# A change to a kernel

A Trainium2 kernel in raw Bass. Each change is traced through the code before it is run; then its result is given, and at the end why.

## The inputs

From the reference program:

~~~python
D_MODEL = 1024
BATCH = 1
SEQ = 256
DEPTH = 1
HG_HEADS = 4
HG_KDIM = 128
HG_VDIM = 128
HG_KWIDTH = HG_HEADS * HG_KDIM
HG_WIDTH = HG_HEADS * HG_VDIM
DA_HEADS = 4
DA_HEAD_DIM = 64
DA_WIDTH = DA_HEADS * 2 * DA_HEAD_DIM
MIX_WIDTH = HG_WIDTH + DA_WIDTH
IN_SIZES = (HG_KWIDTH, HG_KWIDTH, HG_WIDTH, HG_WIDTH, DA_WIDTH, DA_WIDTH, DA_WIDTH)
IN_WIDTH = sum(IN_SIZES)
D_FF = -(-8 * D_MODEL // (3 * 256)) * 256
CHUNK = 64
Q_BLOCK = 128
EPS = 1e-6
N_MOD = 6
GLA_HEADS = 4
GLA_DK = 128
GLA_DV = 256
GLA_QK = GLA_HEADS * GLA_DK
GLA_V = GLA_HEADS * GLA_DV
GLA_GATE_RANK = 16
GLA_GATE_TEMP = 16.0
RET_HEADS = 4
RET_DK = 256
RET_DV = 512
RET_QK = RET_HEADS * RET_DK
RET_V = RET_HEADS * RET_DV
ROPE_BASE = 10000.0
IN_SPLITS = (GLA_QK, GLA_QK, GLA_V, GLA_V, GLA_GATE_RANK, RET_QK, RET_QK, RET_V, RET_V, D_MODEL, D_MODEL)
D_IN = sum(IN_SPLITS)
N_GROUPS = 4
EXPERTS_PER_GROUP = 8
N_EXPERTS = N_GROUPS * EXPERTS_PER_GROUP
TOP_K_IN_GROUP = 2
EXPERT_HIDDEN = 512
def setup_inputs(seed=0):
    out = dict(first_inputs(seed))
    for name, value in second_inputs(seed + 1).items():
        if name != "x":
            out[name + "_2"] = value
    return out
def setup_inputs(seed=0):
    import zlib
    import numpy as np
    out = dict(_drawn_inputs(seed))
    spreads = {}
    factors = {'hgrn_gnorm_w': 3.169,
     'diff_lambda_k1': 5.668,
     'diff_lambda_q2': 5.68,
     'diff_subln_w': 7.13,
     'norm2_w': 5.772,
     'gla_norm_w_2': 11.398,
     'ret_norm_w_2': 11.847,
     'router_group_b_2': 9.086,
     'norm_ffn_w_2': 3.438,
     'router_expert_b_2': 8.0}
    for name, (base, spread) in spreads.items():
        noise = np.random.default_rng([zlib.crc32(name.encode()), seed]).standard_normal(out[name].shape)
        drawn = base * np.exp(spread * noise) if base else spread * noise
        out[name] = __import__('jax').numpy.asarray(drawn.astype(out[name].dtype))
    for name, factor in factors.items():
        out[name] = (out[name] * factor).astype(out[name].dtype)
    return out
~~~

## The kernel

This version passes the check below. Parts that the changes do not touch are left out, as marked.

~~~python
import numpy as np
from contextlib import ExitStack
import concourse.bass as bass
from concourse import mybir
from concourse.alu_op_type import AluOpType as ALU
F32 = mybir.dt.float32
F32R = mybir.dt.float32r
I32 = mybir.dt.int32
U32 = mybir.dt.uint32
ACT = mybir.ActivationFunctionType
AXX = mybir.AxisListType.X
P = 128
T = 256
TT = T // P
D = 1024
KC = D // P
# ... lines 17 to 19 left out
LEVELS = [1, 2, 4, 8, 16, 32, 64, 128, 256]
FF = 2816
FFC = FF // P
NE, NGRP, EPG, HID = 32, 4, 8, 512
CAP = 64
NPAIR = NE // 2
RING = 6
UNITS = 3
UNIT = 1024
SLOT = KC * 256
ARENA = 23824
# ... lines 31 to 33 left out
ROWS = dict(b_ada=0, norm1=48, norm2=56, mixn=64, ffnn=72, fin1=80, lb0=88, lb1=92, gn=96,
# ... lines 35 to 39 left out
    def wait_ge(self, sem, value):
        if value > self.met.get(sem.num, 0):
            self.eng.wait_ge(sem, value)
            self.met[sem.num] = value
# ... lines 44 to 54 left out
        self.banks, self.freed = [], []
# ... lines 56 to 74 left out
def build(nc, a, out):
    ctx = ExitStack()
    with ctx:
        def sem(name):
            return ctx.enter_context(nc.semaphore(name))
        def sb(name, shape, dt=F32, ctx=ctx):
            return ctx.enter_context(nc.sbuf_tensor(name, shape, dt))
        arena = sb("arena", [P, ARENA])
# ... lines 83 to 85 left out
            def take(self, shape, dt=F32):
                n = int(np.prod(shape[1:]))
                v = arena[0:shape[0], self.at:self.at + n]
                self.at += n
                assert self.at <= ARENA, self.at
                if dt != F32:
                    v = v.bitcast(dt)
                if len(shape) == 3:
                    v = v.rearrange("p (a b) -> p a b", a=shape[1])
                elif len(shape) == 4:
                    v = v.rearrange("p (a b c) -> p a b c", a=shape[1], b=shape[2])
                return v
        base_slots = sb("weights", [P, RING, SLOT])
        ident = sb("ident", [P, P])
        ones = sb("ones", [P, P])
        pcol = sb("pcol", [P, P])
        hT = sb("hT", [P, KC, T])
        modc = sb("modc", [P, 48])
        scl = sb("scl", [P, 16])
        lamrow = sb("lamrow", [1, 4, 64])
        lams = sb("lams", [1, 8])
        chainm = sb("chainm", [P, HEADS * T])
        maskf = sb("masks", [P, (len(LEVELS) - 1) * P])
        masks = maskf[:, :].bitcast(U32).rearrange("p (l t) -> p l t", l=len(LEVELS) - 1)
# ... lines 110 to 119 stand in the diff
        XH = sb("XH", [P, KC, T], F32R, ctx=split_memory)
        XL = sb("XL", [P, KC, T], F32R, ctx=split_memory)
        WHL = sb("WHL", [P, UNITS, 2, UNIT], F32R, ctx=split_memory)
        bank = [ctx.enter_context(nc.psum_tensor(f"bank{i}", [P, 512], F32)) for i in range(8)]
        early = Region()
        prow = early.take([P, P])
        xtok = early.take([P, TT, D])
        crow = early.take([KC, P])
        xsq = early.take([P, TT, D])
# ... lines 129 to 132 left out
        hq, hk, hb = (b1.take([P, HEADS, T]) for _ in range(3))
# ... lines 134 to 181 left out
        gq, gk, gb = (b3.take([P, HEADS, T]) for _ in range(3))
# ... lines 183 to 186 left out
        GL = Gated(gated_sems, gated_base[1], Region(b3.at), gq, gk, gv, gb, 256, 1.0 / 16.0, oG)
        merged = Region(ARENA - KC * T).take([P, KC, T])
        mgb = Region(KC * T).take([P, KC, T])
        xtok2 = Region().take([P, TT, D])
# ... lines 191 to 200 left out
        posi = c32[:, :, :].rearrange("p k q -> p (k q)").bitcast(I32)
        theta = small[:, 88:89]
        assert b4.at <= ARENA - KC * T
        b5 = Region(4096)
# ... lines 205 to 243 stand in the diff
            return pcol[:, r:r + 1]
        lbc, oml = small[:, 8:12], small[:, 12:16]
# ... lines 246 to 250 left out
        fin8 = pcol[:, ROWS["fin1"]:ROWS["fin1"] + 8]
        mix8 = pcol[:, ROWS["mixn"]:ROWS["mixn"] + 8]
# ... lines 253 to 257 left out
        G = [half("hf", 1, 0), half("hq", 0, 0), half("hf", 1, 1), half("hq", 0, 1), Gemm("aq", win(4), 0), Gemm("ak", win(5), 0),
# ... lines 259 to 261 left out
        for i, c0 in enumerate(range(0, FF, 512)):
# ... lines 263 to 281 left out
        by = {g.name: g for g in G}
        class Signals:
            pass
        S = Signals()
        S.res = sem("residual")
        S_ev = {"a": sem("evacuated_by_act"), "v": sem("evacuated_by_dve")}
        units, nbank, nev = [], 0, {"a": 0, "v": 0, "r": 0}
# ... lines 289 to 308 left out
        slot_of, nload = {}, 0
        s_slot = [sem(f"slot{i}_loaded") for i in range(RING)]
# ... lines 311 to 342 left out
        S.w_hi, S.w_lo, S.mm = sem("weights_hi"), sem("weights_lo"), sem("unit_multiplied")
        S.x_hi, S.x_lo = sem("x_hi"), sem("x_lo")
# ... lines 345 to 351 stand in the diff
        S.x_a, S.x_v, S.x_p = (sem("start_by_" + n) for n in ("act", "dve", "pe"))
        X_SQUARES, X_RMS, X_RSTD, X_BOUNDS, X_LAMBDA = 2, 3, 4, 5, 6
        S.sqrt_table, S.sq, S.sqw, S.ss, S.rms, S.rstd, S.nrm = (sem("norm_" + n) for n in (
            "table", "squares", "weighed_squares", "sums", "rms", "rstd", "scaled"))
        S.scl, S.lb_v, S.lam_v, S.lam_p, S.chain = (sem(n) for n in (
            "scl", "bounds_dve", "lambda_dve", "lambda_pe", "chain"))
        S.gate_v, S.gate_a, S.hb = sem("forget_dve"), sem("forget_act"), sem("forget_sum")
        S.subs = sem("subln_scaled")
        (S.da_s, S.da_b, S.da_m, S.da_e, S.da_n, S.da_w, S.da_t, S.da_c, S.da_v, S.da_o, S.da_q, S.da_ss, S.da_r,
# ... lines 361 to 371 stand in the diff
            def __init__(self, sems, base):
                (self.score, self.A, self.av, self.out, self.s1, self.mean, self.dev, self.sq, self.s2, self.rms,
                 self.rstd, self.done) = sems[0:12]
# ... lines 375 to 378 left out
        S.g_done = sem("gate_done")
        S.merged, S.xt2, S.xt2c = sem("merged"), sem("h_turned"), sem("h_tokens")
        S.ssq = sem("token_squares")
        S.rn_v, S.rn_a, S.rn, S.rl, S.uT, S.uTa, S.uTv, S.lg, S.rw, S.rt, S.rp, S.posc, S.ex_a, S.ex_b = (
            sem("route_" + n) for n in ("norm_dve", "norm_act", "rows_hi", "rows_lo", "x_turned", "x_features_act",
                                        "x_features_dve", "logits", "weights", "dve", "places", "place_copy", "exp_group", "exp_second"))
        S.m_slots, S.m_r, S.m_rc, S.m_ch, S.m_xa, S.m_xv, S.m_gu, S.m_h1, S.m_h2, S.m_wt, S.m_wc, S.m_cb, S.m_ht, S.m_hc, S.m_dn, S.m_yv, S.m_ya = (
            sem("moe_" + n) for n in ("slots", "rms", "rms_copy", "chosen", "x_act", "x_dve", "gate_up", "gate", "hidden", "weights_turned",
                                      "weights_copy", "combined", "hidden_turned", "hidden_copy", "down", "y_dve", "y_act"))
        S.ov_v, S.ov_p = sem("over_dve"), sem("over_pe")
        S.acc = sem("moe_added")
        S.t_out = sem("last_norm_out")
        NORMS = 2
        stored = sem("stored")
        def tensor(e):
# ... lines 394 to 444 left out
            def gemm(name, before=None):
                g = by[name]
                for u in range(g.nu):
                    w.wait_ge(S.w_lo, g.unit0 + u + 1)
                    hi, lo = unit_halves(g.unit0 + u)
                    for kk in range(g.per):
# ... lines 451 to 453 left out
                        for c in range(TT if g.tok else g.cols // P):
                            b = g.banks[c if g.tok else c // 2]
                            for n, (wp, xp) in enumerate(((hi, XH), (hi, XL), (lo, XH))):
# ... lines 457 to 459 left out
                                else:
                                    o = bank[b][:, c % 2 * T:(c % 2 + 1) * T]
                                    c0 = 256 * (c // 2) + c % 2
# ... lines 463 to 477 left out
            def gated(L, ready, values_ready):
                yield
                n = 0
                for li, m in enumerate(LEVELS):
                    if li == 0:
                        for s in ready:
                            w.wait_ge(*s)
                        Q, K = L.q, L.k
                    else:
                        w.wait_ge(*L.at(L.kmul, li))
                        w.wait_ge(*L.at(L.qmul, li))
                        _, Q, K = L.lev[li % 2]
                    for si, ti in ([(0, 0), (1, 1)] if m <= P else [(0, 1)]):
                        b = 4 + si
                        clear(b)
                        for h in range(HEADS):
                            ins = e.matmul(bank[b][:, h * P:(h + 1) * P], K[:, h, si * P:(si + 1) * P],
                                           Q[:, h, ti * P:(ti + 1) * P], start=True, stop=True)
                        ins.then_inc(L.score, 1)
                        n += 1
                        free[b] = L.at(L.mask, n)
                    if m > 1:
                        yield
                w.wait_ge(*L.at(L.mask, n))
                w.wait_ge(*values_ready)
                pairs = min(2, L.NV)
                for i, (h, c0) in enumerate((h, c0) for h in range(HEADS) for c0 in range(0, L.NV, 2)):
                    b = 4 + i % 2
                    clear(b)
                    for c in range(pairs):
                        vs = slice(h * L.dv + (c0 + c) * P, h * L.dv + (c0 + c + 1) * P)
                        e.matmul(bank[b][:, c * T:(c + 1) * T], L.v[:, 0, vs], L.A0[:, h, :], start=True, stop=False,
                                 skip_group_check=True)
                        ins = e.matmul(bank[b][:, c * T + P:(c + 1) * T], L.v[:, 1, vs], L.A1[:, h, :], start=False,
                                       stop=True, skip_group_check=True)
                    ins.then_inc(L.av, 1)
                    free[b] = L.at(L.out, i + 1)
                yield
                clear(4)
                for h in range(HEADS):
                    w.wait_ge(*L.at(L.sq, h + 1))
                    for c in range(L.NV):
                        ins = token_sums(bank[4][:, 2 * h:2 * h + 2], L.squares(h)[:, c, :], c == 0, c == L.NV - 1)
                ins.then_inc(L.ss, 1)
                free[4] = L.at(L.rms, 1)
                yield
            def gated_spread(L, read):
                w.wait_ge(*L.at(L.rstd, 1))
                for i in range(2):
                    clear(5 - i)
                    for c in range(2):
                        ins = spread(bank[5 - i][:, c * T:(c + 1) * T], head_cols[:, 4 * i + 2 * c:4 * i + 2 * c + 2])
                    ins.then_inc(L.spread, 1)
                    free[5 - i] = (read, 2 * i + 2)
                yield
# ... lines 533 to 681 left out
            def combine(p):
                w.wait_ge(S.m_wc, p + 1)
                for i in range(4):
                    n, j = divmod(i, 2) if p < NPAIR - 1 else (i % 2, i // 2)
                    w.wait_ge(S.m_ya if n else S.m_yv, p + 1)
# ... lines 687 to 693 stand in the diff
            free[2] = (S.cT, 1)
            spin(3, 18)
            for j in range(TT):
                w.wait_ge(S.d_x, 16)
                for half in range(2):
                    b = 4 + 2 * j + half
                    for k in range(4):
                        ins = e.transpose(bank[b][:, k * P:(k + 1) * P], xtok[:, j, (4 * half + k) * P:(4 * half + k + 1) * P],
                                          ident[:, :])
# ... lines 703 to 714 left out
            e.transpose(bank[0][:, 0:NROWS], prow[0:NROWS, :], ident[0:NROWS, 0:NROWS]).then_inc(S.rows_T, 1)
# ... lines 716 to 751 left out
            w.wait_ge(*by["gd"].freed[0])
            w.wait_ge(S.d_gup, 16)
            for hh in range(2):
                clear(6 + hh)
                for c in range(2):
                    h = 2 * hh + c
                    e.matmul(bank[6 + hh][:, c * T:(c + 1) * T], gup[:, h * P:(h + 1) * P], gd, start=True,
# ... lines 759 to 765 stand in the diff
                run(gemm(n))
            w.wait_ge(S.fin, KC)
            for i in range(4):
                j, k0 = i // 2, i % 2 * 4
                clear(4 + i)
                for k in range(4):
                    ins = e.transpose(bank[4 + i][:, k * P:(k + 1) * P], hT[:, k0 + k, j * P:(j + 1) * P], ident[:, :])
# ... lines 773 to 776 left out
            def turn_half(c):
                for j in range(TT):
                    clear(4 + j)
                    w.wait_ge(*by[f"wf{c}"].freed[j])
# ... lines 781 to 815 left out
            for p in range(NPAIR):
                for wi in range(2):
                    b = 4 + wi
                    clear(b)
                    for k in range(KC):
                        half, kk = divmod(k, KC // 2)
                        w.wait_ge(S.m_xv if k // 2 % 2 else S.m_xa, 4 * (p // 2) + k // 4 * 2 + k % 2 + 1)
                        for s_ in range(2):
                            x = moe_load(p, wi, half, s_)
                            w.wait_ge(*moe_landed(x))
                            ins = e.matmul(bank[b][64 * s_:64 * s_ + 64, :], xg[:, k, p % 2 * P + 64 * s_:p % 2 * P + 64 * s_ + 64],
                                           moe_weights(x, 4, HID)[:, kk, :], start=k == 0, stop=k == KC - 1)
                            if kk == KC // 2 - 1:
                                ins.then_inc(S.m_gu, 1)
                    free[b] = (S.m_h2 if wi else S.m_h1, p + 1)
# ... lines 831 to 833 left out
                    e.matmul(bank[6][:, 0:2], ones[:, :], over[:, 0:2], start=True, stop=True).then_inc(S.ov_p, 1)
                    free[6] = (S.ov_v, 4)
# ... lines 836 to 842 stand in the diff
                    combine(p - 1)
# ... lines 844 to 850 stand in the diff
                    choose(p // 2 + 1)
                w.wait_ge(S.m_hc, p + 1)
                for k in range(4):
                    half, kk = divmod(k, 2)
                    for n in range(2):
                        if k == 0:
                            clear(6 + n)
# ... lines 858 to 864 stand in the diff
                free[6], free[7] = (S.m_yv, p + 1), (S.m_ya, p + 1)
            combine(NPAIR - 1)
        def scalar(e):
            w = Waits(e)
            split = [0]
            def split_to(n):
                for U in range(split[0], min(n, len(units))):
                    g, u = units[U]
                    w.wait_ge(*landed(g.name, u // 2))
                    if U >= UNITS:
                        w.wait_ge(S.mm, U - UNITS + 1)
                    e.activation(unit_halves(U)[0], unit_weights(g, u), ACT.Copy).then_inc(S.w_hi, 1)
# ... lines 877 to 945 left out
            def gated(L):
                def decay(li):
                    E = L.lev[li % 2][0]
                    w.wait_ge(*L.at(L.sub, L.subs_done(li)))
                    e.activation(E, E, ACT.Exp, scale=L.escale).then_inc(L.exp, 1)
                decay(1)
                yield
                for li, m in enumerate(LEVELS):
                    if li + 2 < len(LEVELS):
                        decay(li + 2)
                    if m > 1:
                        yield
                n = min(2, L.NV)
                for i in range(HEADS):
                    w.wait_ge(*L.at(L.av, i + 1))
                    e.activation(L.oT[:, i * L.NV:i * L.NV + n, :],
                                 bank[4 + i % 2][:, 0:n * T].rearrange("p (c t) -> p c t", c=n),
                                 ACT.Copy).then_inc(L.out, 1)
                for h in range(HEADS):
                    w.wait_ge(*L.at(L.out, HEADS))
                    e.activation(L.squares(h), L.oT[:, h * L.NV:(h + 1) * L.NV, :], ACT.Square).then_inc(L.sq, 1)
                yield
                w.wait_ge(*L.at(L.ss, 1))
                e.activation(head_cols, bank[4][:, 0:2 * HEADS], ACT.Sqrt, bias=epsc[:, 0:1],
                             scale=1.0 / L.dv).then_inc(L.rms, 1)
                yield
# ... lines 972 to 1016 left out
            def log_decay():
                w.wait_ge(S.z, 4)
                e.activation(gb, z, ACT.Abs).then_inc(S.dec_a, 1)
                w.wait_ge(S.dec_a, 1)
                e.activation(gb, gb, ACT.Exp, scale=-1.0).then_inc(S.dec_a, 1)
                yield
                w.wait_ge(S.dec_a, 2)
                e.activation(gb, gb, ACT.Ln, bias=ones[:, 0:1]).then_inc(S.dec_a, 1)
                yield
# ... lines 1026 to 1184 left out
            def first_features():
                for j in range(TT):
                    w.wait_ge(S.uT, j + 1)
                    e.activation(uTe[:, 0:4, j * P:(j + 1) * P], bank[4 + j][:, :].rearrange("p (k t) -> p k t", k=4),
                                 ACT.Copy).then_inc(S.uTa, 1)
            run(gemm("wf1", evac_res(1), before=first_features))
            w.wait_ge(S.rn_v, 1)
            e.activation(ss[:, 4:6], ss[:, 4:6], ACT.Sqrt, bias=epsc[:, 0:1], scale=1.0 / D).then_inc(S.rn_a, 1)
            w.wait_ge(S.mm, len(units))
            for j in range(TT):
                e.activation(by_chunk(uhi)[:, j, :, :], xtok2[:, j, :].rearrange("p (q k) -> p q k", k=KC),
                             ACT.Copy).then_inc(S.rn, 1)
            w.wait_ge(S.d_late, LATE)
            w.wait_ge(S.rp, 1)
            w.wait_ge(S.rt, RT_DPOS)
            e.activation(pos, bank[6][:, 0:2 * NE].rearrange("p (j e) -> p j e", j=TT), ACT.Copy).then_inc(S.posc, 1)
# ... lines 1201 to 1204 left out
            e.activation(eg, eg, ACT.Exp).then_inc(S.ex_a, 1)
            w.wait_ge(S.rt, RT_E2)
# ... lines 1207 to 1216 stand in the diff
                    e.activation(small[:, 40:41], epsc[:, 0:1], ACT.Sqrt).then_inc(S.sqrt_table, 1)
                w.wait_ge(S.m_wt, p + 1)
                if p >= 2:
# ... lines 1220 to 1240 stand in the diff
                e.activation(sj, sj, ACT.Sqrt, bias=epsc[:, 0:1], scale=1.0 / D).then_inc(S.rms, 1)
            w.wait_ge(S.d_late, LATE)
        def vector(e):
            w = Waits(e)
            split = [0]
            def split_to(n):
                for U in range(split[0], min(n, len(units))):
                    g, u = units[U]
# ... lines 1249 to 1294 left out
            def gated(L, ready):
# ... lines 1296 to 1417 left out
            def residual(gate, base):
                def evac(g):
                    for b_, b in enumerate(g.banks):
                        w.wait_ge(S.mm, g.unit0 + g.nu)
                        w.wait_ge(S.mod, (gate + 8) // 4)
# ... lines 1423 to 1428 left out
            def times_gate(c0):
                def evac(g):
                    for i, b in enumerate(g.banks):
                        n = min(2, g.cols // P - 2 * i)
                        o = hid[:, c0 + 2 * i:c0 + 2 * i + n, :]
                        w.wait_ge(S.mm, g.unit0 + g.nu)
                        w.wait_ge(*by["fg" + g.name[2:]].freed[i])
# ... lines 1436 to 1440 left out
                    split_x(24 + k0 + k, k, hid[:, k0 + k, :])
# ... lines 1442 to 1448 stand in the diff
                yield
                yield
                w.wait_ge(S.dec_a, 3)
                e.scalar_tensor_tensor(out=z, in0=z, scalar=0.0, in1=gb, op0=ALU.min,
# ... lines 1453 to 1459 stand in the diff
                    ins.then_inc(S.rot_v, 1)
                    n[0] += 1
                w.wait_ge(S.d_rotary, 2 * 16)
                w.wait_ge(S.oGn, 4)
# ... lines 1464 to 1583 left out
            def slots_of(p, to, weight):
                for j in range(TT):
                    e.tensor_scalar(to[:, j, :], inpair[:, 2 * j, :, :].rearrange("p b s -> p (b s)"),
                                    weight[:, 2 * j, p:p + 1], None, ALU.mult).then_inc(S.m_slots, 1)
                    nslots[0] += 1
                    w.wait_ge(S.m_slots, nslots[0])
                    e.scalar_tensor_tensor(out=to[:, j, :], in0=inpair[:, 2 * j + 1, :, :].rearrange("p b s -> p (b s)"),
                                           scalar=weight[:, 2 * j + 1, p:p + 1], in1=to[:, j, :], op0=ALU.mult,
                                           op1=ALU.add).then_inc(S.m_slots, 1)
                    nslots[0] += 1
# ... lines 1594 to 1684 left out
            e.tensor_tensor_scan(hb.rearrange("p h t -> p (h t)"), chainm[:, :], hf.rearrange("p h t -> p (h t)"), 0.0,
                                 ALU.mult, ALU.add).then_inc(S.hb, 1)
# ... lines 1687 to 1690 left out
            e.scalar_tensor_tensor(out=scl[:, 8:16], in0=modc[:, 32:40], scalar=1.0,
                                   in1=pcol[:, ROWS["norm2"]:ROWS["norm2"] + 8], op0=ALU.add,
                                   op1=ALU.mult).then_inc(S.scl, 1)
# ... lines 1694 to 1698 left out
            def gate_up():
                for i in range(6):
# ... lines 1701 to 1708 stand in the diff
                for c in range(2):
                    run(gemm(f"dn{part}_{c}", residual(40, 4 * c) if part == 2 else None,
                             before=(lambda: weighed_squares(range(4))) if part == 2 and c else None))
            weighed_squares(range(4, KC))
            w.wait_ge(S.r1, 1)
            e.scalar_tensor_tensor(out=rstd[:, :], in0=r1[:, :], scalar=EPS, in1=bank[5][:, 0:T], op0=ALU.mult,
                                   op1=ALU.add).then_inc(S.rs2, 1)
            norm_rstd(1)
            w.wait_ge(S.rstd, 2)
            for k in range(KC + 2):
                if k < KC:
                    e.scalar_tensor_tensor(out=scratch[:, k, :], in0=hT[:, k, :], scalar=wmix[:, 0, k:k + 1],
                                           in1=rstd[:, :], op0=ALU.mult, op1=ALU.mult).then_inc(S.u2, 1)
                if k >= 2:
                    split_x(46 + k - 2, k - 2, scratch[:, k - 2, :])
# ... lines 1724 to 1730 stand in the diff
                    o = oG[:, 4 * i + c:4 * i + 4:2, :]
                    e.scalar_tensor_tensor(out=o, in0=o, scalar=col("glan", c),
                                           in1=bank[5 - i][:, :].rearrange("p (h t) -> p h t", h=2), op0=ALU.mult,
                                           op1=ALU.mult).then_inc(S.oGn, 1)
            weave([gemm(f"rv{c}") for c in range(4)]
                  + [gemm(f"gg{c}", gate_times(oG, 4 * c, 2 * c, [(S.oGn, 4)])) for c in range(2)]
# ... lines 1737 to 1863 left out
            def count_over():
                w.wait_ge(S.posc, 1)
                e.tensor_scalar(isover, pos, float(CAP), None, ALU.is_ge).then_inc(S.ov_v, 1)
# ... lines 1867 to 1884 left out
            for p in range(NPAIR):
                if p % 2 == 0 and p + 2 < NPAIR:
                    w.wait_ge(S.m_ch, 4 * (p // 2 + 1))
# ... lines 1888 to 1902 stand in the diff
                    weigh_over()
# ... lines 1904 to 1912 stand in the diff
                e.tensor_tensor(o, bank[2 * j + n][:, :], o, ALU.add).then_inc(S.acc, 1)
# ... lines 1914 to 1917 left out
            def scaled(j):
                sj = small[:, 34 + j:35 + j]
# ... lines 1920 to 1929 stand in the diff
            summed(0)
# ... lines 1931 to 1935 left out
        def gpsimd(e):
            w = Waits(e)
            def gated(L, after):
                for s in after:
                    w.wait_ge(*s)
                e.memset(L.A0[:, :, 0:P], 0.0).then_inc(L.zero, 1)
                e.memset(L.A1, 0.0).then_inc(L.zero, 1)
                for i in range(2):
                    e.memset(L.lev[i][1], 0.0).then_inc(L.zero, 1)
                    e.memset(L.lev[i][2], 0.0).then_inc(L.zero, 1)
                def keys(li):
                    m = LEVELS[li]
                    E, _, K = L.lev[li % 2]
                    w.wait_ge(*L.at(L.zero, 6))
                    w.wait_ge(*L.at(L.exp, li))
                    if m <= P:
                        vw = lambda x: x[:, :, :].rearrange("p h (g m) -> p (h g) m", m=m)[:, :, 0:m // 2]
                        e.tensor_tensor(vw(K), vw(L.k), vw(E), ALU.mult).then_inc(L.kmul, 1)
                    else:
                        e.tensor_tensor(K[:, :, 0:P], L.k[:, :, 0:P], E[:, :, 0:P], ALU.mult).then_inc(L.kmul, 1)
                keys(1)
                yield
                for li, m in enumerate(LEVELS):
                    if li + 2 < len(LEVELS):
                        keys(li + 2)
                    if m > 1:
                        yield
# ... lines 1963 to 1981 left out
            e.memset(chainm[:, 0:HEADS * T:CH], 0.0).then_inc(S.chain, 1)
# ... lines 1983 to 1985 left out
            w.wait_ge(S.x_lo, 54)
            e.dma_start(gup, a["gla_gk_up_2"][0]).then_inc(S.d_gup, 16)
            e.dma_start(posi, a["positions_2"].partition_broadcast(P).rearrange("p o t -> p (o t)")).then_inc(S.d_rotary, 16)
            e.dma_start(theta, a["theta"]).then_inc(S.d_rotary, 16)
            run(gated(GL, []))
            w.wait_ge(S.oGn, 4)
# ... lines 1992 to 1995 left out
            for g in range(NGRP):
                e.dma_start(rw[:, :, 4 + 8 * g:12 + 8 * g], a["router_expert_w_2"][0, g].rearrange(
                    "(k p) e -> p k e", p=P)).then_inc(S.d_late, 16)
            e.dma_start(rw[:, :, 0:4], a["router_group_w_2"][0].rearrange("(k p) e -> p k e", p=P)).then_inc(S.d_late, 16)
            e.dma_start(rb[:, 0:4], a["router_group_b_2"].partition_broadcast(P).rearrange(
                "p o e -> p (o e)")).then_inc(S.d_late, 16)
# ... lines 2002 to 2009 stand in the diff
            w.wait_ge(S.pcol, 1)
            e.tensor_tensor(rw, rw, pcol[:, ROWS["ffnn"]:ROWS["ffnn"] + KC].unsqueeze(2).broadcast_to([P, KC, 36]),
                            ALU.mult).then_inc(S.rw, 1)
        def sync(e):
# ... lines 2014 to 2019 left out
            for name in order:
                if name in by:
                    g = by[name]
                    for i, src in enumerate(g.pieces):
# ... lines 2024 to 2026 left out
                        e.dma_start(in_slot(name, i, src.shape[1], g.cols), src).then_inc(s_slot[s], 16)
# ... lines 2028 to 2039 left out
            for p in range(NPAIR):
                for wi, name in enumerate(("gate", "up", "down")):
                    kc = 4 if name == "down" else KC
                    for half in range(2):
                        for s_ in range(2):
                            x = moe_load(p, wi, half, s_)
                            src = a[f"expert_w_{name}_2"][0, 2 * p + s_].rearrange("(p k) n -> p k n", p=P)
                            if x >= len(moe_ring):
                                w.wait_ge(*moe_released(x - len(moe_ring)))
                            elif moe_ring[x][2] is not None:
                                w.wait_ge(*moe_ring[x][2])
                            else:
                                w.wait_ge(*free[moe_ring[x][3]])
                            e.dma_start(moe_weights(x, kc // 2, HID if wi < 2 else D),
                                        src[:, half * kc // 2:(half + 1) * kc // 2, :]).then_inc(moe_landed(x)[0], 16)
            for j in range(TT):
                for n in range(2):
                    w.wait_ge(S.t_out, 2 * j + n + 1)
                    e.dma_start(out[0, j * P:(j + 1) * P, n * 512:(n + 1) * 512],
                                normed[:, j, n * 512:(n + 1) * 512]).then_inc(stored, 16)
# ... lines 2060 to 2073 stand in the diff
        def moe_weights(x, kc, cols):
            return moe_ring[x % len(moe_ring)][0].rearrange("p (k n) -> p k n", k=kc)
        def moe_landed(x):
            _, s, _, i = moe_ring[x % len(moe_ring)]
            return s, 16 * (x // len(moe_ring) + 1 + (base_uses[i] if i is not None else 0))
        def moe_released(x):
# ... lines 2080 to 2082 left out
            half, s_ = divmod(rest - 8, 2)
# ... lines 2084 to 2109 left out
        loop = [nc.alloc_semaphore(f"loop{i}") for i in range(6)]
        first = loop[0].num
        assert [x.num for x in loop] == list(range(first, first + 6))
        l_w, l_pe, l_ac, l_ve = loop[0:3], loop[3], loop[4], loop[5]
        n_over = nc.values_load(flag[0:1, 0:1], min_val=0, max_val=2 * T)
        with nc.If(n_over > 0):
# ... lines 2116 to 2131 left out
            with nc.Fori(0, NE) as ex:
# ... lines 2133 to 2158 left out
                nc.vector.wait_ge(l_ve, 1)
                for i in range(4):
# ... lines 2161 to 2167 left out
                    nc.vector.scalar_tensor_tensor(out=o, in0=bank[4 + i][:, :], scalar=wcol[:, j, :], in1=o,
                                                   op0=ALU.mult, op1=ALU.add).then_inc(l_ve, 1)
                nc.vector.wait_ge(l_ve, 7)
                nc.all_engine_barrier(sems_to_clear=range(first, first + 6))
            ss2 = small[:, 34:36]
            for j in range(TT):
                sj = ss2[:, j:j + 1]
                nc.scalar.activation(uTe[:, 4 * j:4 * j + 4, :].rearrange("p k t -> p (k t)"), xtok2[:, j, :], ACT.Square, accum_out=sj).then_inc(l_ac, 1)
                nc.scalar.wait_ge(l_ac, 2 * j + 1)
                nc.scalar.activation(sj, sj, ACT.Sqrt, bias=epsc[:, 0:1], scale=1.0 / D).then_inc(l_ac, 1)
                nc.vector.wait_ge(l_ac, 2 * j + 2)
                nc.vector.reciprocal(sj, sj).then_inc(l_ve, 1)
# ... lines 2180 to 2187 stand in the diff
                nc.sync.dma_start(out[0, j * P:(j + 1) * P, :], normed[:, j, :]).then_inc(l_w[0], 16)
            nc.sync.wait_ge(l_w[0], 16 * TT)
# ... lines 2190 to 2199 left out
def constants():
# ... lines 2201 to 2209 left out
    lg = np.log(1.0 - 2.0 ** (-5.0 - np.arange(HEADS)))
    dec = np.zeros((P, HEADS, 384), np.float32)
    for h in range(HEADS):
        r0 = np.arange(T)[None, :] - s
        r1 = t - s
# ... lines 2215 to 2233 left out
~~~

## The check

Each version is built for the chip and then run in the instruction-level simulator with its race detector on. The run must end, and the outputs must be finite and agree with the reference within bounds. A version can fail by a data race, a semaphore race, a deadlock, NaN or inf, wrong values, a read of memory that it has not written, or a refusal by the build. The simulator fills memory that was never written with NaN and refuses most reads of bytes that still belong to an earlier tile.

## Change 1, to the kernel above

~~~diff
--- before.py
+++ after.py
@@ -110,10 +110,10 @@
         wmix = sb("wmix", [P, 2, KC])
         flag = sb("flag", [P, 1], I32)
         small = sb("small", [P, 96])
-        c32 = sb("c32", [P, KC, 32])
+        spare = sb("spare", [P, 3 * T])
+        c32 = spare[:, 0:T].rearrange("p (k q) -> p k q", k=KC)
         fold = sb("fold", [P, 1])
-        rstd = sb("rstd", [P, T])
-        r1 = sb("r1", [P, T])
+        rstd, r1 = spare[:, T:2 * T], spare[:, 2 * T:3 * T]
         epsc = sb("epsc", [P, 1])
         eps2 = sb("eps2", [P, 1])
         split_memory = ctx.enter_context(ExitStack())
@@ -205,39 +205,36 @@
         rw = b5.take([P, KC, 36])
         rb = b5.take([P, 36])
         w8 = b5.take([P, KC])
-        frow = b5.take([P, D])
         tri = b5.take([P, P])
         iota = b5.take([P, CAP])
         assert b5.at <= 8192
         full = Region(2048).take([P, TT, D])
         lg = b5.take([P, TT, 36])
         ss = b5.take([P, 8])
-        wpT = [hT[:, i, :] for i in range(2)]
+        wpT = [chainm[:, HID + i * T:HID + (i + 1) * T] for i in range(2)]
         rt = b5.take([P, TT, 96])
         two = 2 * TT
         d12 = b5.take([P, TT, 2, NE])
-        dpos = hT[:, 4, 0:TT * 2 * NE].rearrange("p (j r e) -> p j r e", j=TT, r=2)
         pair = b5.take([P, two, NPAIR])
         wpair = b5.take([P, two, NPAIR])
         par = b5.take([P, two, 2])
         place = b5.take([P, two, 1])
-        ph = hT[:, 5, :].rearrange("p (a s) -> p a s", a=two)
-        inpair = b5.take([P, two, 2, CAP])
         pos = b5.take([P, TT, NE])
         isover = b5.take([P, TT, NE])
         wov = b5.take([P, TT, NE])
         over = b5.take([P, 4])
         wcol = b5.take([P, TT, 1])
-        wpick = [hT[:, 2 + i, :].rearrange("p (j s) -> p j s", j=TT) for i in range(2)]
-        yhalf = b5.take([P, 512])
-        assert b5.at <= ARENA - 8 * SLOT, b5.at
+        wpick = maskf[:, HID:HID + T].rearrange("p (j s) -> p j s", j=TT)
+        assert b5.at <= ARENA - 9 * SLOT, b5.at
+        frow = [spare[:, 0:512], spare[:, 512:768], maskf[:, 768:1024]]
+        FROW = [(0, 512), (512, 768), (768, 1024)]
         b6 = Region(2048)
         xg = b6.take([P, KC, 2 * P])
         normed = Region(2048).take([P, TT, D])
         by_chunk = lambda u: u.rearrange("p j (k q) -> p j q k", k=KC)
         slot_rms = small[:, 48:52].rearrange("p (g c) -> p g c", g=2)
-        hp = [chainm[:, i * HID:(i + 1) * HID] for i in range(2)]
-        hpT = [maskf[:, i * HID:(i + 1) * HID].rearrange("p (k s) -> p k s", k=4) for i in range(2)]
+        hp = chainm[:, 0:HID]
+        hpT = maskf[:, 0:HID].rearrange("p (k s) -> p k s", k=4)
         uTe = hT
         def col(name, k=0):
             r = ROWS[name] + k
@@ -345,7 +342,7 @@
         S.d_ident, S.d_x, S.d_rows, S.d_lam = sem("d_ident"), sem("d_x"), sem("d_rows"), sem("d_lam")
         S.d_ada1 = sem("d_ada1")
         S.d_masks, S.d_gup, S.d_rotary, S.d_late = sem("d_masks"), sem("d_gup"), sem("d_rotary"), sem("d_late")
-        LATE = 11 * 16
+        LATE = 13 * 16
         S.consts, S.rows_T, S.pcol, S.cT = sem("consts"), sem("rows_T"), sem("pcol"), sem("cT")
         S.xT, S.hT_v = sem("xT"), sem("hT")
         S.ada_s, S.ada_a, S.ada_t, S.mod = (sem(n) for n in ("ada_sums", "ada_rows", "ada_turned", "ada_mod"))
@@ -361,11 +358,10 @@
          S.da_d, S.da_sp) = diff_sems
         DA_NORMED = [2, 3, 4, 6]
         S.hg_n, S.hg_g = sem("hg_normed"), sem("hg_gated")
-        S.wm = sem("norm_weights")
         S.r1, S.rs2 = sem("first_norm_sum"), sem("second_norm_sum")
         S.u2, S.fin_a, S.fin_v, S.fin = (sem("first_norm_" + n) for n in ("u", "rms", "rstd", "out"))
-        S.zz, S.z, S.dec_a, S.dec_v, S.gb = (sem("gla_" + n) for n in (
-            "gate_pe", "gate", "decay_act", "decay_dve", "decay_sum"))
+        S.zz, S.z, S.dec_a, S.dec_v = (sem("gla_" + n) for n in (
+            "gate_pe", "gate", "decay_act", "decay_dve"))
         S.oGn = sem("gla_normed")
         S.rot_v, S.rot_a, S.rot_o = (sem("rotary_" + n) for n in ("dve", "act", "pool"))
         class Lane:
@@ -687,7 +683,7 @@
                     b = 2 * j + n
                     if p == 0:
                         clear(b)
-                    e.matmul(bank[b][:, :], wpT[p % 2][:, j * P:(j + 1) * P], yo[p % 2][n],
+                    e.matmul(bank[b][:, :], wpT[p % 2][:, j * P:(j + 1) * P], yo[n],
                              start=p == 0, stop=p == NPAIR - 1, skip_group_check=True).then_inc(S.m_cb, 1)
             w.wait_ge(S.d_ident, 32)
             e.transpose(bank[2][:, 0:KC], crow, ident[0:KC, 0:KC]).then_inc(S.rows_T, 1)
@@ -759,7 +755,7 @@
                              stop=True).then_inc(S.zz, 1)
                 free[6 + hh] = (S.z, 2 * hh + 2)
             weave([gemm(n) for n in ("gk", "gv0", "gv1", "rq0", "rq1", "rk0", "rk1")],
-                  (2, gated(GL, [(S.gb, 1), by["gk"].freed[1]], by["gv1"].freed[1])), (13, gated_spread(GL, S.oGn)))
+                  (2, gated(GL, [(S.hb, 2), by["gk"].freed[1]], by["gv1"].freed[1])), (13, gated_spread(GL, S.oGn)))
             weave([gemm(n) for n in ("rv0", "rv1", "rv2", "rv3", "gg0", "gg1", "ma0", "ma1")],
                   (7, retention(0)), (8, retention(1)))
             for n in ("mb0", "mb1", "rg0", "rg1", "rg2", "rg3", "bg0", "bg1"):
@@ -836,7 +832,7 @@
                 clear(6)
                 w.wait_ge(S.m_slots, weighed(p))
                 for j in range(TT):
-                    ins = e.transpose(bank[6][:, j * P:(j + 1) * P], wpick[p % 2][:, j, :], ident[:, :])
+                    ins = e.transpose(bank[6][:, j * P:(j + 1) * P], wpick[:, j, :], ident[:, :])
                 ins.then_inc(S.m_wt, 1)
                 free[6] = (S.m_wc, p + 1)
                 if p:
@@ -844,7 +840,7 @@
                 clear(7)
                 w.wait_ge(S.m_h2, p + 1)
                 for c in range(4):
-                    ins = e.transpose(bank[7][:, c * P:(c + 1) * P], hp[p % 2][:, c::4], ident[:, :])
+                    ins = e.transpose(bank[7][:, c * P:(c + 1) * P], hp[:, c::4], ident[:, :])
                 ins.then_inc(S.m_ht, 1)
                 free[7] = (S.m_hc, p + 1)
                 if p % 2 and p + 1 < NPAIR:
@@ -858,7 +854,7 @@
                         for s_ in range(2):
                             x = moe_load(p, 2, half, s_)
                             w.wait_ge(*moe_landed(x))
-                            ins = e.matmul(bank[6 + n][64 * s_:64 * s_ + 64, :], hpT[p % 2][:, k, 64 * s_:64 * s_ + 64],
+                            ins = e.matmul(bank[6 + n][64 * s_:64 * s_ + 64, :], hpT[:, k, 64 * s_:64 * s_ + 64],
                                            moe_weights(x, 2, D)[:, kk, n * 512:(n + 1) * 512], start=k == 0, stop=k == 3)
                             if kk == 1:
                                 ins.then_inc(S.m_dn, 1)
@@ -1207,10 +1203,10 @@
             e.activation(e2, e2, ACT.Exp).then_inc(S.ex_b, 1)
             for p in range(NPAIR):
                 w.wait_ge(S.m_gu, 8 * p + 4)
-                if p >= 2:
-                    w.wait_ge(S.m_ht, p - 1)
+                if p:
+                    w.wait_ge(S.m_ht, p)
                 w.wait_ge(S.m_rc, p // 2 + 1)
-                e.activation(hp[p % 2], bank[4][:, :], ACT.Silu,
+                e.activation(hp, bank[4][:, :], ACT.Silu,
                              scale=slot_rms[:, p // 2 % 2, p % 2:p % 2 + 1]).then_inc(S.m_h1, 1)
                 if p == NPAIR - 1:
                     w.wait_ge(S.sqrt_table, 4)
@@ -1220,21 +1216,21 @@
                     w.wait_ge(S.m_cb, 4 * (p - 1))
                 e.activation(wpT[p % 2], bank[6][:, 0:T], ACT.Copy).then_inc(S.m_wc, 1)
                 w.wait_ge(S.m_ht, p + 1)
-                if p >= 2:
-                    w.wait_ge(S.m_dn, 8 * (p - 1))
-                e.activation(hpT[p % 2], bank[7][:, :].rearrange("p (k s) -> p k s", k=4), ACT.Copy).then_inc(S.m_hc, 1)
+                if p:
+                    w.wait_ge(S.m_dn, 8 * p)
+                e.activation(hpT, bank[7][:, :].rearrange("p (k s) -> p k s", k=4), ACT.Copy).then_inc(S.m_hc, 1)
                 if p % 2 and p + 1 < NPAIR:
                     slot_norms(p // 2 + 1, 6)
                     chosen(p // 2 + 1)
                 w.wait_ge(S.m_dn, 8 * p + 8)
-                if p >= 2:
-                    w.wait_ge(S.m_cb, 4 * (p - 1))
-                e.activation(yo[p % 2][1], bank[7][:, :], ACT.Copy).then_inc(S.m_ya, 1)
+                if p:
+                    w.wait_ge(S.m_cb, 4 * p)
+                e.activation(yo[1], bank[7][:, :], ACT.Copy).then_inc(S.m_ya, 1)
             for j in range(TT):
                 for n in range(2):
                     i = 2 * j + n
                     w.wait_ge(S.acc, i + 1)
-                    e.activation(yo[0][n], xtok2[:, j, n * 512:(n + 1) * 512], ACT.Square,
+                    e.activation((hp, maskf[:, 0:HID])[n], xtok2[:, j, n * 512:(n + 1) * 512], ACT.Square,
                                  accum_out=small[:, 44 + i:45 + i]).then_inc(S.sq, 1)
                 w.wait_ge(S.ss, NORMS + j + 1)
                 sj = small[:, 34 + j:35 + j]
@@ -1442,7 +1438,7 @@
             def weighed_squares(ks):
                 for k in ks:
                     w.wait_ge(S.res, KC + k + 1)
-                    w.wait_ge(S.wm, 2)
+                    w.wait_ge(S.scl, 5)
                     e.scalar_tensor_tensor(out=sq2[:, k, :], in0=hT[:, k, :], scalar=wmix[:, 1, k:k + 1],
                                            in1=hT[:, k, :], op0=ALU.mult, op1=ALU.mult).then_inc(S.sqw, 1)
             def log_decay():
@@ -1453,7 +1449,7 @@
                                        op1=ALU.subtract).then_inc(S.dec_v, 1)
                 w.wait_ge(S.dec_v, 1)
                 e.tensor_tensor_scan(gb.rearrange("p h t -> p (h t)"), chainm[:, :],
-                                     z.rearrange("p h t -> p (h t)"), 0.0, ALU.mult, ALU.add).then_inc(S.gb, 1)
+                                     z.rearrange("p h t -> p (h t)"), 0.0, ALU.mult, ALU.add).then_inc(S.hb, 1)
             def rotate():
                 n = [0]
                 def then(ins):
@@ -1701,8 +1697,8 @@
                     yield from gemm(f"fg{i}")
                     yield from gemm(f"fu{i}", times_gate(4 * i), before=(lambda: split_hid(0, 8)) if i == 5 else None)
             weave([gate_up()], (5, ada(range(10, 12))))
-            e.tensor_tensor(wmix[:, 0, :], fin8, mix8, ALU.mult).then_inc(S.wm, 1)
-            e.tensor_tensor(wmix[:, 1, :], fin8, fin8, ALU.mult).then_inc(S.wm, 1)
+            e.tensor_tensor(wmix[:, 0, :], fin8, mix8, ALU.mult).then_inc(S.scl, 1)
+            e.tensor_tensor(wmix[:, 1, :], fin8, fin8, ALU.mult).then_inc(S.scl, 1)
             for part, (k0, kn) in enumerate([(0, 8), (8, 8), (16, 6)]):
                 if part:
                     split_hid(k0, kn)
@@ -1724,7 +1720,7 @@
             run(gemm("gd"))
             run(gemm("gq"))
             weave([gemm(n) for n in ("gk", "gv0", "gv1", "rq0", "rq1", "rk0", "rk1")],
-                  (-1, log_decay()), (2, gated(GL, [(S.gb, 1), by["gk"].freed[1]])))
+                  (-1, log_decay()), (2, gated(GL, [(S.hb, 2), by["gk"].freed[1]])))
             for i in range(2):
                 w.wait_ge(*GL.at(GL.spread, i + 1))
                 for c in range(2):
@@ -1888,15 +1884,15 @@
                     for i in range(2):
                         slots_of(p + 2 + i, pick[:, :, i * P:(i + 1) * P], pair)
                     assert nslots[0] == picked(p // 2 + 1)
-                if p >= 2:
-                    w.wait_ge(S.m_wt, p - 1)
-                slots_of(p, wpick[p % 2], wpair)
+                if p:
+                    w.wait_ge(S.m_wt, p)
+                slots_of(p, wpick, wpair)
                 assert nslots[0] == weighed(p)
                 w.wait_ge(S.m_gu, 8 * p + 8)
                 w.wait_ge(S.m_h1, p + 1)
                 w.wait_ge(S.m_rc, p // 2 + 1)
-                e.scalar_tensor_tensor(out=hp[p % 2], in0=bank[5][:, :], scalar=slot_rms[:, p // 2 % 2, p % 2:p % 2 + 1],
-                                       in1=hp[p % 2], op0=ALU.mult, op1=ALU.mult).then_inc(S.m_h2, 1)
+                e.scalar_tensor_tensor(out=hp, in0=bank[5][:, :], scalar=slot_rms[:, p // 2 % 2, p % 2:p % 2 + 1],
+                                       in1=hp, op0=ALU.mult, op1=ALU.mult).then_inc(S.m_h2, 1)
                 if p == 0:
                     count_over()
                 if p == 1:
@@ -1904,9 +1900,9 @@
                 if p % 2 and p + 1 < NPAIR:
                     chosen(p // 2 + 1)
                 w.wait_ge(S.m_dn, 8 * p + 8)
-                if p >= 2:
-                    w.wait_ge(S.m_cb, 4 * (p - 1))
-                e.tensor_copy(yo[p % 2][0], bank[6][:, :]).then_inc(S.m_yv, 1)
+                if p:
+                    w.wait_ge(S.m_cb, 4 * p)
+                e.tensor_copy(yo[0], bank[6][:, :]).then_inc(S.m_yv, 1)
             def added(j, n):
                 o = xtok2[:, j, n * 512:(n + 1) * 512]
                 w.wait_ge(S.m_cb, 4 * (NPAIR - 1) + 2 * j + n + 1)
@@ -1920,10 +1916,11 @@
                 w.wait_ge(S.rms, NORMS + j + 1)
                 e.reciprocal(sj, sj).then_inc(S.rstd, 1)
                 w.wait_ge(S.rstd, NORMS + j + 1)
-                for n in range(2):
-                    c = slice(n * 512, (n + 1) * 512)
-                    e.scalar_tensor_tensor(out=normed[:, j, c], in0=xtok2[:, j, c], scalar=sj, in1=frow[:, c],
-                                           op0=ALU.mult, op1=ALU.mult).then_inc(S.t_out, 1)
+                for f_, (c0, c1) in zip(frow, FROW):
+                    ins = e.scalar_tensor_tensor(out=normed[:, j, c0:c1], in0=xtok2[:, j, c0:c1], scalar=sj, in1=f_,
+                                                 op0=ALU.mult, op1=ALU.mult)
+                    if c1 % 512 == 0:
+                        ins.then_inc(S.t_out, 1)
             added(0, 0)
             added(0, 1)
             added(1, 0)
@@ -2002,8 +1999,10 @@
             e.dma_start(rb[:, 4:36], a["router_expert_b_2"].rearrange("o g e -> o (g e)").partition_broadcast(
                 P).rearrange("p o e -> p (o e)")).then_inc(S.d_late, 16)
             e.dma_start(w8, a["norm_ffn_w_2"].rearrange("o (p k) -> p (o k)", p=P)).then_inc(S.d_late, 16)
-            e.dma_start(frow, a["norm_final_w_2"].rearrange("(o e) -> o e", o=1).partition_broadcast(P).rearrange(
-                "p o e -> p (o e)")).then_inc(S.d_late, 16)
+            w.wait_ge(S.fin, KC)
+            for f_, (c0, c1) in zip(frow, FROW):
+                e.dma_start(f_, a["norm_final_w_2"][c0:c1].rearrange("(o e) -> o e", o=1).partition_broadcast(P).rearrange(
+                    "p o e -> p (o e)")).then_inc(S.d_late, 16)
             e.dma_start(tri, a["tri"]).then_inc(S.d_late, 16)
             e.dma_start(iota, a["iota"]).then_inc(S.d_late, 16)
             w.wait_ge(S.d_late, LATE)
@@ -2060,14 +2059,18 @@
         split_memory.close()
         uhi, ulo = (sb("rows_" + n, [P, TT, D], F32R)[:, :, :] for n in ("hi", "lo"))
         pick = sb("picks", [P, TT, 2 * P], F32R)
-        yeven, yodd = sb("y_even", [P, D]), sb("y_odd", [P, 512])
-        yo = [(yeven[:, 0:512], yeven[:, 512:1024]), (yodd[:, :], yhalf)]
+        y = sb("y", [P, D])
+        yo = [y[:, 0:512], y[:, 512:1024]]
+        dpos = y[:, 0:TT * 2 * NE].rearrange("p (j r e) -> p j r e", j=TT, r=2)
+        ph = y[:, T:2 * T].rearrange("p (a s) -> p a s", a=two)
+        inpair = sb("in_pair", [P, two * 2 * CAP])[:, :].rearrange("p (a b s) -> p a b s", a=two, b=2)
         late = sb("late_weights", [P, 2, SLOT])
-        arena_ring = [(arena[:, ARENA - (8 - i) * SLOT:ARENA - (7 - i) * SLOT], sem(f"arena_slot{i}_loaded"),
-                       (S.x_lo, 86 if i == 7 else 78), None) for i in range(8)]
-        moe_ring = arena_ring[0:7] + [(base_slots[:, (nload + i) % RING, :], s_slot[(nload + i) % RING], None,
+        arena_ring = [(arena[:, ARENA - (9 - i) * SLOT:ARENA - (8 - i) * SLOT], sem(f"arena_slot{i}_loaded"),
+                       (S.x_lo, 86 if i == 8 else 78), None) for i in range(9)]
+        moe_ring = arena_ring[0:8] + [(base_slots[:, (nload + i) % RING, :], s_slot[(nload + i) % RING], None,
                                        (nload + i) % RING) for i in range(RING)]
-        moe_ring += arena_ring[7:] + [(late[:, i, :], sem(f"late_slot{i}_loaded"), (S.mm, len(units)), None) for i in range(2)]
+        moe_ring += arena_ring[8:] + [(late[:, i, :], sem(f"late_slot{i}_loaded"), (S.mm, len(units)), None) for i in range(2)]
+        moe_ring += [(hT[:, :, :].rearrange("p k t -> p (k t)"), sem("h_slot_loaded"), (S.lg, TT), None)]
         base_uses = [(nload + RING - 1 - s) // RING for s in range(RING)]
         def moe_load(p, wi, half, s_):
             return 12 * p + 4 * wi + 2 * half + s_
@@ -2180,8 +2183,10 @@
                 nc.vector.wait_ge(l_ve, 2 * j + 1)
                 if j == 0:
                     nc.vector.wait_ge(stored, 16 * 2 * TT)
-                nc.vector.scalar_tensor_tensor(out=normed[:, j, :], in0=xtok2[:, j, :], scalar=sj, in1=frow,
-                                               op0=ALU.mult, op1=ALU.mult).then_inc(l_ve, 1)
+                for f_, (c0, c1) in zip(frow, FROW):
+                    ins = nc.vector.scalar_tensor_tensor(out=normed[:, j, c0:c1], in0=xtok2[:, j, c0:c1], scalar=sj, in1=f_,
+                                                         op0=ALU.mult, op1=ALU.mult)
+                ins.then_inc(l_ve, 1)
                 nc.sync.wait_ge(l_ve, 2 * j + 2)
                 if j == 0:
                     nc.sync.wait_ge(stored, 16 * 2 * TT)
~~~

### Trace

1. Hunks in order.
   - c32, rstd and r1 become views of `spare` [P,768].
   - b5 loses frow, inpair and yhalf. wpT moves to chainm[512:1024], wpick to maskf[512:768], frow to spare plus maskf[768:1024]. hp and hpT become single.
   - LATE goes from 11 to 13. S.wm folds into S.scl and S.gb into S.hb.
   - PE uses single yo, wpick, hp and hpT. ACT and DVE waits tighten by one trip. The last squares go to hp and maskf[0:512].
   - `scaled` uses three pieces. Pool waits S.fin and issues three frow loads.
   - yo, dpos and ph live in `y`; inpair is a new tensor. The arena ring has 9 slots and hT becomes a ring slot. The overflow tail uses three pieces.

2. Space in `spare`: 256+256+256 = 768, the same floats as before. Freed by split_memory: XH 2048 + XL 2048 + WHL 6144 = 10240 floats. Taken afterwards: rows 4096, picks 512, y 1024, in_pair 4·2·64 = 512, late 4096, which is 10240. The old set had y_odd's 512 in place of in_pair, so the growth is zero.

3. Does b5 stay below the ninth arena slot? The limit is 23824−18432 = 5392. From 4096: rw 288→4384, rb→4420, w8→4428, tri→4556, iota→4620, lg→4692, ss→4700, rt→4892, d12→5020, pair→5084, wpair→5148, par→5156, place→5160, pos→5224, isover→5288, wov→5352, over→5356, wcol→5358. The assert holds with 34 floats spare.

4. The new slot 0 covers 5392..7440 and waits (S.x_lo, 78). Splits: 24 before hid, 22 for hid to 46, then 8 to 54. The remaining gated and merged splits fit 78 and 86, though their lines are left out. mgb at 2048..4096 and xtok2 at 0..2048 lie below the slot. merged, the last 2048 floats, is now i==8, which keeps wait 86. The neighbour starting at 7440 used the same 78. Nothing printed lives in 5392..7440 after that point.

5. Ring length: 8+6+1+2+1 = 18 over 192 loads. x=0..7 are arena, 8..13 base, 14 arena with wait 86, 15 and 16 late, 17 hT. Load 17 is p=1, rest 5 (up, half 0, s_=1). `moe_landed(17)` gives 16·(0+1+0), and at x=35 gives 32. All tuples have four fields. hT flattens to 8·256 = 2048 = SLOT. Only h_slot_loaded counts those loads.

6. Is hT free when S.lg reaches TT? Its late readers are the PE transposes after S.fin, then uTe for the logits. wpT, wpick, dpos and ph all leave hT in this change, so nothing printed in the MoE loop touches it. The overflow tail writes uTe only after the loop. The logits increment is left out; a value of TT fits one per token tile. Could the wait block sync? Routing weights come on the Pool queue, and sync has already issued all layer weights, so no cycle shows.

7. hp: ACT at p waits `S.m_ht, p`, meaning transposes of p−1 completed. At p=1 that is 1, at p=15 it is 15. DVE rewrites hp only after m_h1 p+1. hpT: m_dn rises at k=1,3 for two n and two s_, 8 per pair; the wait 8p covers every down matmul of p−1. wpick: `S.m_wt, p` covers the transposes of p−1. All three increments precede the waiters' needs, because PE issues them in trip p−1.

8. yo: ACT and DVE wait `S.m_cb, 4 * p`. PE issues combine(p−1) before down(p), so m_cb reaches 4p without needing yo of p. At p=1 the value is 4 and at p=15 it is 60; combine(15) follows m_yv and m_ya at 16. This closes without a cycle. wpT stays double: writing p needs combine(p−2), m_cb 4(p−1), as printed, in disjoint halves of chainm[512:1024].

9. dpos is y[0:128] and ph is y[256:512], overwritten by DVE's `yo[0]` at p=0. Does anything read them later? slots_of reads inpair, which has its own 512 floats. ACT's yo[1] is y[512:1024], disjoint. count_over at p=0 reads pos; weigh_over at p=1 is left out, so a dpos read there cannot be seen. Its declared companions wov, isover and pos are kept in b5. These bytes alias WHL unit 0, but dpos follows the routing matmuls, issued by PE after the last unit. The Trainium skill's TensorE page says matmuls finish in program order, so WHL reads are done by then.

10. frow: spare[0:768] and maskf[768:1024], beside hpT 0:512 and wpick 512:768. Who still reads the old bytes? u2 reads rstd before x_lo 54, which Pool has waited for; `w.wait_ge(S.fin, KC)` covers the first-norm output. Masks of GL precede oGn 4, also waited by Pool. posi in c32 feeds rotation; the Pool wait in 1992 to 1995 is left out. The passing late loads into 4096 upward already had to follow the work stored there.

11. LATE: 4 expert + 1 group + 2 rb + w8 + 3 frow + tri + iota = 13. It agrees, and waiting for the total is safe for a shared DMA semaphore. Could Pool's S.fin wait deadlock? PE needs fin before its token transposes, ahead of routing, so the producer likely does not need LATE; apart from the late loads themselves, the only later Pool op is the rw product.

12. S.hb: one DVE scan gives 1, the second gives 2, both readers ask 2. S.scl: two wmix products reach 5 only if three increments came earlier; one is printed, for scl[:,8:16], and lines 1687 to 1698 are partly left out. If only two existed, DVE would hang in weighed_squares. This stays open, with no printed evidence of a wrong count.

13. scaled: pieces end at 512, 768, 1024, and t_out rises at 512 and 1024, so two per j match `2 * j + n + 1`. The middle piece has no increment; the third follows it on VectorE, whose queue the skill's PSUM page calls strict FIFO. Completion order is not stated in that sentence, but the later op's end is the signal, and the per-op drain leaves the middle one finished first. The overflow tail has the same form.

14. Final squares: hp was last read by the transposes (m_ht 16 waited by ACT), maskf[0:512] by down (m_dn 128 waited by ACT). frow[2] is untouched. Square outputs match [P,512].

15. Weighing: every printed rotation count and size agrees. Open risks, in order of meeting: the scl count of 5 (hang), the frow load that overwrites posi, and a hidden dpos read. The riskiest new access is the hT weight load, closed by `(S.lg, TT)` together with the removal of the four hT scratch views. The forecast is a pass, with a hang as the leading alternative.

Verdict before the run: it passes the check (chance of passing: 73 in 100).

### Result

The version passed the check. It also gave the right result on a Trainium2 chip.

## Why change 1 passed

A near version failed with a data race:

~~~text
RaceCondition: Single-core race (core 0)
WRITE(y) without proper synchronization with prior op READ(y) which is PE instruction #6805, but this WRITE is only synchronized with PE instructions through #6803.
Prior Instruction I-11694 :  PE Matmult out=[dt.float32@bank2_set:[[512, 128], [1, 512]]] in=[dt.float32@y_set:[[1024, 128], [1, 512]], dt.float32@chainm_set+896:[[1024, 128], [1, 128]]] start_tensor_calc=False stop_tensor_calc=True tile_size=(128, 128) tile_position=(0, 0)  update:S[moe_combined]++1
[cut]
~~~

From that version to this one:

~~~diff
--- before.py
+++ after.py
@@ -1231,5 +1231,5 @@
                     i = 2 * j + n
                     w.wait_ge(S.acc, i + 1)
-                    e.activation(yo[n], xtok2[:, j, n * 512:(n + 1) * 512], ACT.Square,
+                    e.activation((hp, maskf[:, 0:HID])[n], xtok2[:, j, n * 512:(n + 1) * 512], ACT.Square,
                                  accum_out=small[:, 44 + i:45 + i]).then_inc(S.sq, 1)
                 w.wait_ge(S.ss, NORMS + j + 1)
~~~

The place that broke in the near version was the scratch for the last squares, now that one `y` serves every trip. In the last `combine`, `divmod(i, 2) if p < NPAIR - 1 else (i % 2, i // 2)` multiplies `yo[0]` first for j=0 and again, two matmuls later, for j=1. Scalar's first square waits only `w.wait_ge(S.acc, i + 1)`, and the first add waits `S.m_cb` at 4·15+1 = 61, so the j=1 read of `yo[0]`, which raises it to 63, may still be running.

The near version wrote `yo[n]` there. Its message names a PE read of `y` with chainm+896 = 512+256+128, the second `wpT` at j=1; the write was ordered only through #6803, two matmuls before #6805. The message as cut does not print the write itself, but the diff below the message changes only the squares' output, and of the four squares only the first writes `yo[0]` with `S.m_cb` known to be no more than 61.

This version writes `(hp, maskf[:, 0:HID])[n]`. Scalar has already waited `S.m_ht` at 16 for hp's last transposes and `S.m_dn` at 8·15+8 = 128 for the last down matmuls reading hpT. The deciding rule, from code and message: a wait on one matmul's count does not cover a later matmul reading the same buffer.

The trace in hindsight. The forecast was right. Step 14 decided it, naming m_ht 16 and m_dn 128, though it did not mention why `yo` would have failed there.

Step 13 is false in "the per-op drain leaves the middle one finished first": the Trainium skill's VectorE page calls the drain a start-to-start gap, not a data-visibility fence. The piece 512 to 768 has no increment of its own; the runs passed, but that page does not supply this reason.

Steps 4, 6, 9, 10 and 12 rested partly on left-out lines. The simulator pass settles for the checker that `S.scl` reaches 5, that the `frow` loads do not race with `posi`, and that no late read of `dpos` breaks. Step 15 ranked the hT load riskiest; the near run broke at the squares.

To carry over. When double buffers become single and one is reused as scratch at the end, list every read of it in the last trip, in issue order, and check that the scratch write's wait reaches the last of them rather than the first.
